# A change to a kernel

A Trainium2 kernel in raw Bass. Each change is traced through the code before it is run; then its result is given, and at the end why.

## The inputs

From the reference program:

~~~python
D_MODEL = 2048
BATCH = 1
SEQ = 256
DEPTH = 2
DEC_BATCH = 8
DEC_SEQ = 8
PAST_LEN = 2048
PAGE_SIZE = 128
N_EVEN = (DEPTH + 1) // 2
N_ODD = DEPTH // 2
NORM_EPS = 1e-5
NEG_INF = -1e30
SSD_INNER = D_MODEL
SSD_HEADDIM = 64
SSD_HEADS = SSD_INNER // SSD_HEADDIM
SSD_GROUPS = 4
SSD_STATE = 128
SSD_CONV = 4
SSD_CHUNK = 128
CONV_CH = SSD_INNER + 2 * SSD_GROUPS * SSD_STATE
SC_DIM = D_MODEL
SC_WIDTH = 3
EV_SPLITS = [SSD_INNER, CONV_CH, SSD_HEADS, SC_DIM, SC_DIM, SC_DIM, SC_DIM]
EV_IN = sum(EV_SPLITS)
EV_MIX = SSD_INNER + SC_DIM
ATT_HEADS = 16
KV_HEADS = 4
HEAD_DIM = 128
Q_PER_KV = ATT_HEADS // KV_HEADS
ATT_Q = ATT_HEADS * HEAD_DIM
ATT_KV = KV_HEADS * HEAD_DIM
ATT_IN = 2 * ATT_Q + 2 * ATT_KV
MOBA_BLOCK = 256
MOBA_TOPK = 3
MOBA_QCHUNK = 16
PAGES_PER_BLOCK = MOBA_BLOCK // PAGE_SIZE
N_MEM = 256
CA_HEADS = 4
CA_HEAD_DIM = 128
CA_W = CA_HEADS * CA_HEAD_DIM
kernel_name = 'hybrid_ssd_shortconv_moba_memxattn_step'
~~~

The reference program's inputs, by name, type and shape:

~~~text
x_prompt: float32 [1, 256, 2048]
x_sample: float32 [8, 8, 2048]
mem_prompt: float32 [1, 256, 2048]
cache_k: float32 [1, 160, 128, 4, 128]
cache_v: float32 [1, 160, 128, 4, 128]
page_table: int32 [8, 16]
state_conv: float32 [1, 8, 3, 3072]
state_ssm: float32 [1, 8, 32, 64, 128]
state_sc: float32 [1, 8, 2, 2048]
cache_mem_k: float32 [2, 8, 256, 4, 128]
cache_mem_v: float32 [2, 8, 256, 4, 128]
norm_mix_w: float32 [2, 2048]
norm_cross_w: float32 [2, 2048]
norm_mem_w: float32 [2, 2048]
final_norm_w: float32 [2048]
ev_w_in: float32 [1, 2048, 13344]
ev_conv_w: float32 [1, 4, 3072]
ev_conv_b: float32 [1, 3072]
ev_dt_bias: float32 [1, 32]
ev_a_log: float32 [1, 32]
ev_d_skip: float32 [1, 32]
ev_norm_w: float32 [1, 2048]
ev_sc_w: float32 [1, 3, 2048]
ev_w_out: float32 [1, 4096, 2048]
od_w_in: float32 [1, 2048, 5120]
od_w_out: float32 [1, 2048, 2048]
ca_w_q: float32 [2, 2048, 1024]
ca_w_kv: float32 [2, 2048, 1024]
ca_w_out: float32 [2, 512, 2048]
~~~

## The kernel

This version passes the check below. Parts that the changes do not touch are left out, as marked.

~~~python
from contextlib import ExitStack, contextmanager
import numpy as np
import concourse.bass as bass
from concourse import mybir
F32 = mybir.dt.float32
F32R = mybir.dt.float32r
I32 = mybir.dt.int32
ACT = mybir.ActivationFunctionType
ALU = mybir.AluOpType
AX = mybir.AxisListType
ds = bass.ds
D = 2048
KC = D // 128
TP = 256
NB, TS = 8, 8
TSA = NB * TS
T = TP + TSA
EPS = 1e-5
# ... lines 19 to 34 left out
VA_MIX, VA_CROSS, VA_FIN, VA_EV, VA_MEM, VA_N = 0, 32, 64, 80, 96, 128
VB_CW, VB_CB, VB_N = 0, 96, 120
# ... lines 37 to 59 left out
    col = np.arange(64)
# ... lines 61 to 71 left out
class Trunk:
    def __init__(self, nc, d):
        self.nc, self.d = nc, d
        self.src, self.through = [], []
        self.tile_bank, self.prior = [], []
        self.held = []
    def sems(self, label, names):
        made = {n: self.nc.alloc_semaphore(name=f"{label}_{n}") for n in names}
# ... lines 80 to 86 left out
    def at(self, name, kb, shape, dtype=F32):
        return self.nc.alloc_sbuf_tensor_at(name, shape, dtype, offset=BASE + int(kb * KB))
# ... lines 89 to 91 left out
        src, cols = self.src[n]
# ... lines 93 to 103 left out
    def __init__(self, e, srcs, cols=128, ntok=T, banks=(0, 1, 2, 3)):
        self.e, self.ntok, self.slots = e, ntok, len(srcs)
        self.tps = cols // 128
        self.kch = KC // self.tps
        self.slot0, self.tile0 = len(e.src), len(e.tile_bank)
        self.tiles = self.slots * self.tps
        for i, s in enumerate(srcs):
            e.src.append((s, cols))
            e.through.append(self.tile0 + (i + 1) * self.tps)
        for t in range(self.tiles):
            b = banks[t % len(banks)]
            e.prior.append(max([i for i, x in enumerate(e.tile_bank) if x == b], default=None))
            e.tile_bank.append(b)
    def bank(self, t):
        return self.e.bank[self.e.tile_bank[self.tile0 + t]]
    def parts(self, pe, t, rhs, ready=None):
# ... lines 120 to 141 left out
    def tile(self, pe, t, rhs, ready=None):
        for _ in self.parts(pe, t, rhs, ready):
            pass
# ... lines 145 to 180 left out
    def __init__(self, sem):
        self.sem, self.n = sem, 0
# ... lines 183 to 186 left out
    def hold(self, eng, n=None):
        eng.wait_ge(self.sem, self.n if n is None else n)
class Fills:
    def __init__(self, e, s, banks):
        self.e, self.s, self.banks = e, s, banks
        self.items, self.nth, self.count = [], [], {"v": 0, "s": 0}
# ... lines 193 to 199 left out
    def tensor(self, pe, f):
        nb = len(self.banks)
        _, parts, rows, _, _ = self.items[f]
        if f >= nb:
            self.out_of(pe, f - nb)
        for col, src, k, m in parts:
            t = self.e.nc.tensor.transpose(self.e.bank[self.banks[f % nb]][0:m, col:col + k], src, self.e.ident[0:k, 0:k])
        t.then_inc(self.s["turned"], 1)
    def copy(self, eng, f):
        who, _, rows, width, out = self.items[f]
        src = self.e.bank[self.banks[f % len(self.banks)]][0:rows, 0:width]
        if len(out.shape) == 3:
            src = src.rearrange("p (a b) -> p a b", a=out.shape[1])
# ... lines 213 to 216 left out
            self.e.nc.vector.tensor_copy(out, src).then_inc(self.s["out_v"], 1)
class Opening:
    SEMS = ["consts_in", "memw_in", "rows_in", "mem_in0", "mem_in1", "mem_in2", "mem_in3", "x_in", "turned", "out_v", "out_s", "mem_hi", "mem_lo", "x_hi", "x_lo",
            "mem_squares", "x_squares", "sums", "var", "std", "mem_r", "x_r", "dtw_in", "dtw", "dt_done", "dt_raw",
            "dt_turned", "dt_out", "conv_in", "sc_in", "stored", "spilled"]
    def __init__(self, e, kv):
# ... lines 223 to 225 left out
        self.rows, self.wrows = e.at("vec_rows", 204, [128, 3, 128]), e.at("mem_w_rows", 205.5, [32, 128])
# ... lines 227 to 241 left out
        rows, mr, xr = self.rows, self.mr, self.xr
# ... lines 243 to 251 left out
        for j in range(8):
            for c in self.x_of(j):
                cs = slice(128 * c, 128 * c + 128)
# ... lines 255 to 258 left out
        for j in range(8):
            self.head(*((1, j - 1) if j else (0, 7)))
            if j in (4, 5):
                c0 = 12 * (j - 4)
# ... lines 263 to 272 left out
    def sync(self, sp):
# ... lines 274 to 276 left out
        for i in range(4):
            cs = slice(512 * i, 512 * i + 512)
# ... lines 279 to 299 left out
        for layer in range(2):
# ... lines 301 to 375 left out
    def mem_high(self, act, layer, c):
        e = self.e
        e.nc.scalar.activation(self.mem_split[0][:, c, :], self.memt[:, c, :], ACT.Copy,
                               scale=e.va[:, VA_MEM + KC * layer + c:VA_MEM + KC * layer + c + 1]).then_inc(self.s["mem_hi"], 1)
# ... lines 380 to 436 left out
    def x_high(self, act, c):
        e = self.e
        e.nc.scalar.activation(e.a_split[0][:, c, :], e.xt[:, c, :], ACT.Copy,
                               scale=e.va[:, VA_MIX + c:VA_MIX + c + 1]).then_inc(self.s["x_hi"], 1)
# ... lines 441 to 479 left out
        v.tensor_scalar(self.mem_rstd[:], e.bank[7][:, 0:NM], 1.0 / D, EPS, ALU.mult, ALU.add).then_inc(s["var"], 1)
# ... lines 481 to 497 left out
                v.tensor_scalar(e.r[:], e.bank[7][:, 0:T], 1.0 / D, EPS, ALU.mult, ALU.add).then_inc(s["var"], 1)
# ... lines 499 to 527 left out
class Conv:
    PAD = CW - 1 + TP + NB * (CW - 1 + TS)
    SEMS = ["zeroed", "hist", "step", "conv_done", "silu_done", "tails"]
    def __init__(self, e, p, opening):
        self.e, self.p, self.o = e, p, opening
        self.s = e.sems("conv", self.SEMS)
        self.pad = [e.at(f"conv_pad{i}", 182 + 1.375 * i, [128, self.PAD]) for i in range(2)]
        self.y = [e.at(f"conv_y{i}", 184.75 + 1.375 * i, [128, self.PAD]) for i in range(2)]
        self.chain = Chain(self.s["step"])
    def by_batch(self, a):
        return a[:, CW - 1 + TP:self.PAD].rearrange("p (b t) -> p b t", b=NB)
    def scalar(self, act, j):
# ... lines 540 to 549 left out
        if j:
            c = j - 1
            act.wait_ge(s["conv_done"], c + 1)
            y, bias, dst = self.y[c % 2], e.vb[:, VB_CB + c:VB_CB + c + 1], e.xbc(c)
# ... lines 554 to 586 left out
class ShortConv:
    PAD = SCW - 1 + TP + NB * (SCW - 1 + TS)
    SEMS = ["zeroed", "hist", "step", "conv_done", "tails", "gate", "made"]
    def __init__(self, e, p, opening):
        self.e, self.p, self.o = e, p, opening
        self.s = e.sems("sc", self.SEMS)
        self.t1 = e.at("sc_c", 182, [128, T])
        self.pad = e.at("sc_pad", 183.25, [128, self.PAD])
        self.y = e.at("sc_y", 184.625, [128, self.PAD])
        self.u = e.at("sc_u", 186, [128, T])
        self.t2 = e.at("sc_gate", 187.25, [128, T])
        self.chain = Chain(self.s["step"])
# ... lines 599 to 632 left out
        bank, n = p.bank(t), self.PAD - SCW + 1
# ... lines 634 to 676 left out
class Scan:
# ... lines 678 to 680 left out
    SEMS = ["heads_in", "sel_in", "step", "exp_a", "minus_abs", "exped_u", "a_ready", "sums", "hi3", "lo3", "lo3_r", "dec_raw",
# ... lines 682 to 684 left out
    def __init__(self, e, opening, conv):
        nc = e.nc
        self.e, self.o, self.conv = e, opening, conv
        self.s = e.sems("scan", self.SEMS)
        ring = e.sems("scan", [f"s0_{k}{i}" for k in ("in", "stored") for i in range(4)])
        self.s0_in, self.s0_stored = [[ring[f"s0_{k}{i}"] for i in range(4)] for k in ("in", "stored")]
        self.chain = Chain(self.s["step"])
        H3 = [128, 3, SSD_HEADS]
        self.a, self.acs, self.dtd = e.at("scan_a", 200.375, H3)[:], e.at("scan_acs", 200.75, H3), e.at("scan_dtd", 201.125, H3)
        self.etot = e.at("scan_etot", 201.5, H3)
        self.etot_hp = e.at("scan_etot_hp", 201.875, [128, KC, NB])
        self.sp3 = e.at("scan_sums3", 202.375, [96, T], F32R)
        self.dhp = e.at("scan_dhp", 203.625, [128, KC])
        self.head = e.at("head_rows", 203.6875, [128, 2, SSD_HEADS])
        self.x, self.u, self.q, self.w = [e.at(f"softplus_{n}", 188 + 0.375 * i, H3) for i, n in enumerate("xuqw")]
        self.dec = e.at("scan_dec", 189.5, H3)
        self.th, self.th2 = e.at("sums_hi", 191, [96, T], F32R), e.at("sums_lo_r", 192.25, [96, T], F32R)
        self.tl = e.at("sums_lo", 193.5, [96, T])
        self.tot8 = e.at("batch_totals", 194.75, [SSD_HEADS, NB])
        self.sel = e.at("sel3", 194.875, [96, SSD_HEADS])
        self.spm, self.onesr = e.at("sums_by_head", 195.5, [96, 8, 128], F32R), e.at("ones_r", 199.5, [96, 128], F32R)
        self.drow = e.at("d_skip_row", 195.125, [128, SSD_HEADS])
        self.mx, self.ce = e.at("scan_mx", 4, [128, 8, 128]), e.at("scan_ce", 8, [128, 8, 128])
        self.s0 = [e.at(f"s0_{i}", 12 + 2 * i, [128, 4, 128]) for i in range(4)]
        self.s0t = [e.at(f"s0t_{i}", 20 + 2 * i, [128, 512]) for i in range(2)]
        self.xr, self.xd = e.at("scan_xr", 174, [128, 512]), e.at("scan_xd", 176, [128, 512])
        self.st, self.pst = e.at("scan_state", 178, [128, 512]), e.at("state_rows", 180, [128, 4, 128])
        self.bmk = e.at("b_masked", 188.5, [TSA, 4, 128])
        self.btok, self.cbm = e.at("scan_btok", 192.5, [128, 128]), e.at("scan_cbm", 193, [128, 128])
# ... lines 714 to 763 left out
    def tensor_early(self, pe, j):
        e, s, o, mm = self.e, self.s, self.o, self.e.nc.tensor.matmul
        if j == 11:
# ... lines 767 to 770 left out
            for u in range(3):
                n, tri, blk, _ = self.unit(u)
# ... lines 773 to 869 left out
    def mask(self, dve, k):
        s, (g, u) = self.s, divmod(k, 3)
        n, _, _, tok = self.unit(u)
# ... lines 873 to 876 left out
    def tensor(self, pe, kind, g, a):
        e, s, nc, mm = self.e, self.s, self.e.nc, self.e.nc.tensor.matmul
        if kind == "A":
            u, k = a, 3 * g + a
            n, tri, _, tok = self.unit(u)
# ... lines 882 to 943 left out
        if kind == "N":
# ... lines 945 to 958 left out
            for r in range(2):
                b = self.ORDER[2 * a + r]
                pe.wait_ge(s["s0t"], q + r + 1)
                for hh in range(8):
                    p0, c0 = 64 * (hh % 2), (hh // 2) * TSA + TS * b
# ... lines 964 to 966 left out
    def scalar(self, act, kind, g, a):
        e, s, f = self.e, self.s, self.e.nc.scalar.activation
        if kind == "A":
# ... lines 970 to 981 left out
            for q in range(2):
                act.wait_ge(s["spread"], 2 * k + q + 1)
                for hh in range(4):
                    h = 8 * g + 4 * q + hh
                    m = f(self.mx[0:n, 4 * q + hh, 0:n], e.bank[self.SP + q][0:n, hh * n:hh * n + n], ACT.Relu,
                          scale=-1.0, bias=self.acs[0:n, u, h:h + 1])
# ... lines 988 to 1009 left out
    def join(self, dve, g, u):
        e, s, k = self.e, self.s, 3 * g + u
        n, _, _, tok = self.unit(u)
# ... lines 1013 to 1019 left out
    def vector(self, dve, kind, g, a):
        e, s, v, h = self.e, self.s, self.e.nc.vector, self.chain
        if kind == "A":
            u, k = a, 3 * g + a
            n, tri, _, tok = self.unit(u)
# ... lines 1025 to 1080 left out
class Gate:
    SEMS = ["silu", "gated", "first", "squared", "added", "sums", "var", "std", "rstd", "normed", "y_hi", "y_lo", "ysc_hi", "ysc_lo",
            "xt_in", "step"]
    def __init__(self, e, p, scan, sc):
        self.e, self.p, self.scan, self.sc = e, p, scan, sc
        self.s = e.sems("gate", self.SEMS)
        self.rg = e.at("group_r", 144, [128, GROUPS, T])
        self.z = [e.at(f"gate_z{i}", 149 + 1.25 * i, [128, T]) for i in range(2)]
        self.sq = e.at("gate_sq", 151.5, [128, T])
        self.acc = e.at("gate_sums", 152.75, [128, T])
        self.ysc_split = [e.at("ysc_hi", 184, [128, KC, T], F32R), e.at("ysc_lo", 154, [128, KC, T], F32R)]
        self.y_split = [e.at("y_hi", 84, [128, KC, T], F32R), e.at("y_lo", 124, [128, KC, T], F32R)]
# ... lines 1093 to 1137 left out
        v.tensor_tensor(self.acc[:], self.acc[:], self.sq[:], ALU.add).then_inc(s["added"], 1)
# ... lines 1139 to 1143 left out
    def sums(self, pe, g):
# ... lines 1145 to 1151 left out
        e.nc.tensor.matmul(e.bank[6 + g % 2][:, 0:T], e.ones, self.acc[:], start=True, stop=True).then_inc(s["sums"], 1)
# ... lines 1153 to 1155 left out
        e.nc.vector.tensor_scalar(self.rg[:, g, :], e.bank[6 + g % 2][:, 0:T], 1.0 / 512, EPS, ALU.mult, ALU.add).then_inc(s["var"], 1)
# ... lines 1157 to 1181 left out
class TailRows:
    SEMS = ["turned", "out_v", "out_s", "stored"]
    def __init__(self, e, scan, conv, sc):
        self.e, self.scan, self.conv, self.sc = e, scan, conv, sc
        self.s = e.sems("tails", self.SEMS)
        self.rows = [e.at(f"tail_rows{i}", 174 + 2 * i, [27, 512]) for i in range(4)]
        self.f = Fills(e, self.s, (3, 4, 5))
        self.count = CCH // 4 + KC // 4
        for i in range(self.count):
            src, c, n = (e.tail, 4 * i, 27) if i < 6 else (e.sctail, 4 * (i - 6), 18)
            self.f.add("s", [(128 * a, src[:, c + a, :], 128, n) for a in range(4)], n, 512, self.rows[i % 4][0:n, :])
    def tensor(self, pe, i):
        if i == 0:
            pe.wait_ge(self.scan.s["pst_out"], GROUPS)
            pe.wait_ge(self.scan.s["s0t"], NB * GROUPS)
            pe.wait_ge(self.conv.s["tails"], CCH)
            pe.wait_ge(self.sc.s["tails"], KC)
        if i < self.count:
            self.f.tensor(pe, i)
# ... lines 1201 to 1207 left out
    def pool(self, pool):
        d, s = self.e.d, self.s
        for i in range(self.count):
            self.f.out_of(pool, i)
            k = "conv" if i < 6 else "sc"
            cs = slice(512 * i, 512 * i + 512) if i < 6 else slice(512 * (i - 6), 512 * (i - 6) + 512)
# ... lines 1214 to 1217 left out
class Residual:
    SEMS = ["squared", "added", "x_hi", "x_lo", "sums", "var", "std", "rstd"]
    def __init__(self, e, label, p, sq_kb, wcol=None, sums_bank=7):
        self.e, self.p, self.wcol, self.bank = e, p, wcol, sums_bank
        self.s = e.sems(label, self.SEMS)
        self.sq = [e.at(f"{label}_sq{i}", sq_kb + 1.25 * i, [128, T]) for i in range(2)]
        if wcol is not None:
            self.split = [e.at(f"{label}_x_hi", 104, [128, KC, T], F32R), e.at(f"{label}_x_lo", 184, [128, KC, T], F32R)]
    def vector(self, dve, t):
        e, p = self.e, self.p
        p.done(dve, t)
        e.nc.vector.tensor_tensor(e.xt[:, t, :], e.xt[:, t, :], p.bank(t)[:, 0:T], ALU.add).then_inc(e.bank_free, 1)
    def scalar(self, act, t):
        e, s, a = self.e, self.s, self.e.nc.scalar.activation
        act.wait_ge(e.bank_free, self.p.tile0 + t + 1)
        if self.wcol is not None:
            a(self.split[0][:, t, :], e.xt[:, t, :], ACT.Copy, scale=e.va[:, self.wcol + t:self.wcol + t + 1]).then_inc(s["x_hi"], 1)
        if t >= 3:
            act.wait_ge(s["added"], t - 2)
        a(e.squares if t == 0 else self.sq[t % 2][:], e.xt[:, t, :], ACT.Square).then_inc(s["squared"], 1)
    def vector_split(self, dve, t):
# ... lines 1239 to 1243 left out
        if t:
            dve.wait_ge(s["squared"], t + 1)
            if t > 1:
                dve.wait_ge(s["added"], t - 1)
            v.tensor_tensor(e.squares, e.squares, self.sq[t % 2][:], ALU.add).then_inc(s["added"], 1)
# ... lines 1249 to 1252 left out
    def norm_tensor(self, pe):
        e, s = self.e, self.s
        pe.wait_ge(s["added"], KC - 1)
        e.nc.tensor.matmul(e.bank[self.bank][:, 0:T], e.ones, e.squares, start=True, stop=True).then_inc(s["sums"], 1)
    def norm_var(self, dve):
        e, s = self.e, self.s
        dve.wait_ge(s["sums"], 1)
        e.nc.vector.tensor_scalar(e.r[:], e.bank[self.bank][:, 0:T], 1.0 / D, EPS, ALU.mult, ALU.add).then_inc(s["var"], 1)
    def norm_scalar(self, act):
        e, s = self.e, self.s
        act.wait_ge(s["var"], 1)
        e.nc.scalar.activation(e.r[:], e.r[:], ACT.Sqrt).then_inc(s["std"], 1)
    def norm_vector(self, dve):
        e, s = self.e, self.s
        dve.wait_ge(s["std"], 1)
        e.nc.vector.reciprocal(e.r[:], e.r[:]).then_inc(s["rstd"], 1)
        dve.wait_ge(s["rstd"], 1)
def even_layer(e, kv, p_xbc, p_sc, p_z, p_evs, p_evy):
# ... lines 1271 to 1278 left out
    res = Residual(e, "evy", p_evy, 149, VA_CROSS)
    end = p_evy.slot0 + p_evy.slots
    with nc.Block() as block:
        @block.sync
        def _(sp):
# ... lines 1284 to 1287 left out
        def _(pool):
# ... lines 1289 to 1294 left out
            pool.wait_ge(o.s["stored"], 64)
        @block.tensor
        def _(pe):
# ... lines 1298 to 1318 left out
        def _(act):
# ... lines 1320 to 1363 left out
        def _(dve):
# ... lines 1365 to 1421 left out
            for j in range(KC + 1):
                if j == 0:
                    res_s.vector(dve, KC - 1)
                    gate.y_low(dve, KC - 1)
                else:
                    res.vector(dve, j - 1)
                if j < KC:
                    e.low(dve, m + j + AHEAD)
                if j:
# ... lines 1431 to 1460 stand in the diff
    for step in steps:
        run(pe, step)
class Cross:
    SEMS = ["kr_in0", "kr_in1", "kr_in2", "vm_in", "v_in0", "v_in1", "v_in2", "turned", "turn_out", "zeroed", "q_out",
# ... lines 1465 to 1472 stand in the diff
        self.kr_in = [self.s[f"kr_in{i}"] for i in range(3)]
        self.qt, self.gt = e.at(f"{L}_q", 84, [128, CAH, T]), e.at(f"{L}_g", 89, [128, CAH, T])
        self.vm, self.km = e.at(f"{L}_vm", 94, [128, 2, 512]), e.at(f"{L}_km", 98, [128, CAH, NM])
        self.kt = [e.at(f"{L}_kt{b}", 124 + 4 * b, [128, CAH, NM]) for b in range(NB)]
        self.kr = [e.at(f"{L}_krows{i}", 156 + 4 * i, [128, 2, 512]) for i in range(3)]
        self.vr = [e.at(f"{L}_vrows{b}", kb, [128, 2, 512]) for b, kb in enumerate((168, 172, 176, 156, 160, 164, 124, 128))]
        self.qm = e.at(f"{L}_qm", 180, [128, NB, CAH, 32])
        self.p_, self.pt = e.at(f"{L}_p", 102, [128, 2, TP]), e.at(f"{L}_pt", 204, [128, 512])
        self.sp_, self.spt = e.at(f"{L}_sp", 132, [128, 2, NM]), e.at(f"{L}_spt", 134, [128, 512])
        self.orows = e.at(f"{L}_orows", 136, [128, 2, 512])
        self.split = [e.at(f"{L}_o_{p}", 140 + 5 * i, [128, CAH, T], F32R) for i, p in enumerate(("hi", "lo"))]
        self.th = [e.at(f"{L}_tanh{i}", kb, [128, T]) for i, kb in enumerate((26.5, 206.5))]
        self.nm1, self.den1, self.rec1, self.nm, self.den, self.rec = [
            e.at(f"{L}_{n}", 206 + 0.0625 * i, [128, 2]) for i, n in enumerate(("negmax1", "den1", "rec1", "negmax", "den", "rec"))]
        self.fill = {}
        for qr in range(32):
            for step in self.steps(qr):
                if step[0] in ("K", "pT", "pO", "XT", "OT"):
                    self.fill[step] = len(self.fill)
# ... lines 1492 to 1505 left out
        for b, at in enumerate((18, 18, 19, 19, 20, 20, 21, 22)):
# ... lines 1507 to 1516 left out
    def out_of(self, eng, key):
        eng.wait_ge(self.s["turn_out"], self.fill[key] + 1)
    def turned(self, eng, key):
        eng.wait_ge(self.s["turned"], self.fill[key] + 1)
# ... lines 1521 to 1525 left out
    def sync(self, sp):
        e, s, d, layer, m = self.e, self.s, self.e.d, self.layer, self.p.slot0
        rows = lambda a: a.rearrange("(t p) h n -> p t (h n)", p=128)
        def keys(c):
            if c >= 3:
                self.turned(sp, ("K", c - 3, 1))
            src = d["cache_mem_k"][layer, c - 1] if c else d["mem_k_o"][layer, 0]
            sp.dma_start(self.kr[c % 3][:], rows(src)).then_inc(self.kr_in[c % 3], 16)
        def values(b):
# ... lines 1535 to 1538 left out
            sp.dma_start(self.vr[b][:], rows(d["cache_mem_v"][layer, b])).then_inc(s[f"v_in{min(b // 3, 2)}"], 16)
        if layer:
            sp.wait_ge(e.pe_tile, self.p.tile0)
        for c in range(3):
            keys(c)
        sp.dma_start(self.vm[:], rows(d["mem_v_o"][layer, 0])).then_inc(s["vm_in"], 16)
# ... lines 1545 to 1555 left out
    def tensor(self, pe, step):
# ... lines 1557 to 1564 left out
        if kind == "pS":
            pe.wait_ge(e.bank_free, self.p.tile0 + u + 1)
# ... lines 1567 to 1601 left out
        if kind == "V":
# ... lines 1603 to 1608 left out
            for k in range(2):
                for h in range(CAH):
                    c0 = 128 * (2 * k + u // 4) + 32 * h
# ... lines 1612 to 1614 left out
        if kind == "OT":
            pe.wait_ge(s["o_rows"], u + 1)
# ... lines 1617 to 1620 left out
    def scalar(self, act, step):
# ... lines 1622 to 1626 left out
        bank = e.bank[self.TN[self.fill[step] % 3]]
        if kind == "K":
            kt = self.kt[u - 1] if u else self.km
            f(kt[:, :, 128 * a:128 * a + 128], bank[:].rearrange("p (h m) -> p h m", h=CAH), ACT.Copy).then_inc(s["turn_out"], 1)
        if kind == "pT":
            if u:
                self.turned(act, ("pO", u - 1, 0))
            f(self.pt[:], bank[:], ACT.Copy).then_inc(s["turn_out"], 1)
        if kind == "pO":
            f(self.qt[:, u, 0:TP], bank[:, 0:TP], ACT.Copy).then_inc(s["turn_out"], 1)
        if kind == "XT":
            f(self.spt[:], bank[:], ACT.Copy).then_inc(s["turn_out"], 1)
# ... lines 1639 to 1653 left out
    def rows(self, act, g):
# ... lines 1655 to 1657 left out
        self.e.nc.scalar.activation(self.orows[:, g, :], self.e.bank[self.OUT[g]][:], ACT.Copy, scale=self.rec[:, g:g + 1]).then_inc(s["o_rows"], 1)
    def gate_scalar(self, act, h):
        e, s = self.e, self.s
        act.wait_ge(e.bank_free, self.p.tile0 + CAH + h + 1)
# ... lines 1662 to 1666 left out
    def split_scalar(self, act, h):
# ... lines 1668 to 1672 left out
        else:
            act.wait_ge(s["s_gated"], 2 if h == CAH - 1 else 4)
        k, c = self.part(h)
        self.e.nc.scalar.activation(self.split[0][:, k, c], self.qt[:, k, c], ACT.Copy).then_inc(s["hi"], 1)
# ... lines 1677 to 1681 left out
    def zero(self, dve):
        dve.wait_ge(self.rin.s["added"], KC - 1)
        self.e.nc.vector.memset(self.qm[:], 0.0).then_inc(self.s["zeroed"], 1)
    def evacuate(self, dve, t):
        e, v = self.e, self.e.nc.vector
        self.p.done(dve, t)
        src = self.p.bank(t)[:, 0:T]
        if t < CAH:
            v.scalar_tensor_tensor(self.qt[:, t, :], src, QSCALE, e.r[:], ALU.mult, ALU.mult).then_inc(e.bank_free, 1)
        else:
            v.scalar_tensor_tensor(self.gt[:, t - CAH, :], src, 0.5, e.r[:], ALU.mult, ALU.mult).then_inc(e.bank_free, 1)
    def samples(self, dve):
        e, s, v = self.e, self.s, self.e.nc.vector
        dve.wait_ge(s["zeroed"], 1)
        dve.wait_ge(e.bank_free, self.p.tile0 + CAH)
# ... lines 1697 to 1703 left out
    def inverse(self, dve):
        s = self.s
        dve.wait_ge(s["exped"], 2)
        self.e.nc.vector.reciprocal(self.rec[:], self.den[:]).then_inc(s["recips"], 1)
# ... lines 1708 to 1713 left out
    def prompt_normed(self, dve, h):
        s, v = self.s, self.e.nc.vector
        dve.wait_ge(s["p_exped"], h + 1)
        v.reciprocal(self.rec1[:], self.den1[:]).then_inc(s["p_recip"], 1)
# ... lines 1718 to 1731 left out
    def gate_samples(self, dve, h0, h1):
# ... lines 1733 to 1735 left out
        for g in range(2):
# ... lines 1737 to 1740 left out
            v.tensor_tensor(x, o, gate, ALU.mult).then_inc(s["s_gated"], 1)
    def rhs(self, k):
        return self.split[0][:, k, :], self.split[1][:, k, :]
    def tensor_program(self, pe):
        p, po, rin = self.p, self.po, self.rin
        for j in range(8):
            parts = p.parts(pe, j, rin.rhs, rin.ready if j == 0 else None)
            for qi in range(4):
                weave(pe, parts, list(self.steps(4 * j + qi)), self.tensor)
            for _ in parts:
                pass
            if j == 0:
                rin.norm_tensor(pe)
        first = list(range(po.tps))
        pe.wait_ge(self.s["lo"], CAH)
# ... lines 1756 to 1763 stand in the diff
            for qi in range(4):
                qr = 4 * j + qi
                if qi == 1:
                    if j == 1:
                        rin.norm_scalar(act)
                    if 2 <= j < 6:
                        self.prompt_exps(act, j - 2)
                    if j >= 5:
# ... lines 1772 to 1774 left out
                if qr == 28:
                    self.rows(act, 0)
                    self.rows(act, 1)
                if qi == 2 and m + j + AHEAD < last:
# ... lines 1779 to 1781 left out
                if qi == 3 and j >= 5:
                    self.split_scalar(act, j - 5)
        self.split_scalar(act, CAH - 1)
        self.gate_scalar(act, 3)
        self.split_scalar(act, CAH)
        for t in range(po.tiles + 1):
            n = m + 8 + t // po.tps + AHEAD
            if t % po.tps == 0 and t < po.tiles and n < last:
# ... lines 1790 to 1795 stand in the diff
        for j in range(8):
            for qi in range(4):
                qr = 4 * j + qi
                if qi == 0:
                    if j == 1:
                        rin.norm_var(dve)
                        rin.norm_vector(dve)
                    if j:
# ... lines 1804 to 1817 left out
                if qi == 3:
                    if j == 7:
                        self.gate_samples(dve, 0, CAH - 1)
                    if m + j + AHEAD < last and j < 7:
# ... lines 1822 to 1825 left out
        self.split_vector(dve, CAH - 1)
        self.evacuate(dve, 7)
        self.gate_vector(dve, 3)
        self.gate_samples(dve, CAH - 1, CAH)
        self.split_vector(dve, CAH)
        if m + 7 + AHEAD < last:
            e.low(dve, m + 7 + AHEAD)
# ... lines 1833 to 1838 stand in the diff
            if t > 1:
                res.vector_split(dve, t - 2)
class Moba:
    SEMS = ["tables_in", "table_in", "spilled", "xt_in", "rows_stored", "step", "tanh", "gated", "q_out",
            "turned", "turn_out", "scores", "own_scores", "biased", "own_biased", "biases", "exped", "recips", "v_used", "o_ready", "o_rows",
            "p_scores", "p_biased", "p_max", "p_exped", "p_recip", "p_probs", "g_hi", "g_lo", "gs_gated", "swish", "v_late0", "v_late1"]
    BASE0, PERIOD = 40, 12
    SC, TN, MI, PR = 2, (3, 4, 5), 6, 7
    TAIL, CHUNKS, SHARED = 14, 5, 26
    def __init__(self, e, p_in, p_out, res_in):
        self.e, self.p, self.po, self.rin = e, p_in, p_out, res_in
        self.res = Residual(e, "odo", p_out, 179, VA_CROSS + KC)
        self.s = e.sems("moba", self.SEMS)
        ring = e.sems("moba", [f"{k}_in{i}" for k in "kv" for i in range(4)])
# ... lines 1853 to 1929 left out
    def out_of(self, eng, key, f=0):
        eng.wait_ge(self.s["turn_out"], self.fill[key, f] + 1)
    def turned(self, eng, key, f=0):
        eng.wait_ge(self.s["turned"], self.fill[key, f] + 1)
# ... lines 1934 to 1939 left out
    def page(self, eng, kind, Q, bi, free):
        e, U, q = self.e, Q // 4, Q % 4
        hp, b, c = U // 4, 2 * (U % 4) + bi, 2 * Q + bi
        src = e.d[f"cache_{kind}"][0].rearrange("n t h c -> n t (h c)")
        dst, sem = self.kring if kind == "k" else self.vring, self.landed(kind, Q, bi)[0]
        for g in range(4):
            page = eng.value_load(self.table[0:1, ds(b * NPG + 4 * q + g, 1)], min_val=0, max_val=src.shape[0] - 1)
            if g == 0 and free:
                eng.wait_ge(*free)
            eng.dma_start(dst[c % 4][:, g:g + 1, :], src[ds(page, 1), :, 256 * hp:256 * hp + 256].rearrange("n t c -> t n c")).then_inc(sem, 16)
    def sync(self, sp):
        e, s, d = self.e, self.s, self.e.d
        sp.wait_ge(self.rin.s["x_lo"], KC)
# ... lines 1953 to 1971 left out
    def pool(self, pool):
        e, s, d = self.e, self.s, self.e.d
        pool.wait_ge(self.rin.s["x_lo"], KC)
        pool.dma_start(e.spill, e.xt[:].rearrange("p c t -> p (c t)")).then_inc(s["spilled"], 16)
# ... lines 1976 to 1980 left out
        def store_keys(n):
            self.out_of(pool, ("rows", self.order.index(16 + n), 0))
            pool.dma_start(d["k_prompt_o"][0, 0].rearrange("(t p) h c -> p t h c", p=128)[:, :, n, :], self.krows[n % 2][:, 0:2, :]).then_inc(s["rows_stored"], 16)
            pool.dma_start(d["k_sample_o"][0].rearrange("b t h c -> (b t) h c")[:, n, :], self.krows[n % 2][0:TSA, 2, :]).then_inc(s["rows_stored"], 16)
# ... lines 1985 to 1987 left out
        for Q in range(32):
# ... lines 1989 to 1991 left out
            if Q == 31:
                self.out_of(pool, ("rows", self.order.index(23), 0))
                pool.dma_start(d["v_prompt_o"][0, 0].rearrange("(t p) h c -> p t (h c)", p=128), self.vrows[:, 0:2, :]).then_inc(s["rows_stored"], 16)
                pool.dma_start(d["v_sample_o"][0].rearrange("b t h c -> (b t) (h c)"), self.vrows[0:TSA, 2, :]).then_inc(s["rows_stored"], 16)
# ... lines 1996 to 1999 left out
        pool.dma_start(e.xt[:].rearrange("p c t -> p (c t)"), e.spill).then_inc(s["xt_in"], 16)
# ... lines 2001 to 2006 left out
    def tensor(self, pe, step):
        e, s, nc, mm = self.e, self.s, self.e.nc, self.e.nc.tensor.matmul
        kind, U, a = step
        if kind == "rows":
            n = self.order[U] - 16
            pe.wait_ge(e.bank_free, self.p.tile0 + U + 1)
            bank = self.turn_bank(pe, step)
            src = self.kt[:, n, :] if n < 4 else self.vt[n % 2]
# ... lines 2015 to 2056 left out
        if kind == "V":
# ... lines 2058 to 2060 left out
            if a < 4:
                Q = 4 * U + a
# ... lines 2063 to 2078 left out
            nc.tensor.transpose(self.turn_bank(pe, step)[:, 0:128], self.orows[:], e.ident).then_inc(s["turned"], 1)
# ... lines 2080 to 2097 left out
        if kind == "pO":
# ... lines 2099 to 2102 left out
            cs = slice(128 * (h // G4), 128 * (h // G4) + 128)
# ... lines 2104 to 2108 left out
        def bank(i=0):
# ... lines 2110 to 2214 left out
    def evacuate(self, dve, j):
# ... lines 2216 to 2218 left out
        src = p.bank(j)[:, 0:T]
# ... lines 2220 to 2228 left out
        dst = self.kt[:, n - 16, :] if n < 20 else self.vt[n % 2][:] if n < 24 else self.tb[n % 2][:]
# ... lines 2230 to 2267 left out
    def scored(self, dve, U, a):
        e, s, v, h = self.e, self.s, self.e.nc.vector, self.chain
        if a == 4:
# ... lines 2271 to 2273 left out
            v.tensor_tensor(self.pp_own[:], e.bank[self.PR][:, 128:128 + TSA], self.own[:, U, :], ALU.add).then_inc(s["own_biased"], 1)
# ... lines 2275 to 2279 left out
        bank, p = e.bank[self.SC], self.pp[n % self.CHUNKS][:]
# ... lines 2281 to 2290 left out
    def inverse(self, dve, U):
        s, v, h = self.s, self.e.nc.vector, self.chain
        dve.wait_ge(s["exped"], 9 * U + 9)
        if U:
            dve.wait_ge(s["o_rows"], U)
        h.put(v.tensor_reduce(self.den1[:], self.den[:], AX.X, ALU.add))
        h.hold(dve)
        v.reciprocal(self.rec[:], self.den1[:]).then_inc(s["recips"], 1)
    def unit_out(self, dve, U):
# ... lines 2300 to 2304 left out
        v.tensor_scalar(self.orows[:], e.bank[self.MI][:, 0:128], self.rec[:], None, ALU.mult).then_inc(s["o_rows"], 1)
# ... lines 2306 to 2311 left out
        bank = e.bank[self.PR]
# ... lines 2313 to 2319 left out
    def prompt_normed(self, dve, h):
        s, v = self.s, self.e.nc.vector
        dve.wait_ge(s["p_exped"], h + 1)
        v.reciprocal(self.rec1[:], self.den2[:]).then_inc(s["p_recip"], 1)
# ... lines 2324 to 2328 left out
    def tensor_program(self, pe):
        p, po, rin, n = self.p, self.po, self.rin, len(self.order)
        for j in range(n):
            parts = p.parts(pe, j, rin.rhs, rin.ready if j == 0 else None)
# ... lines 2333 to 2343 left out
        for j in range(1, KC):
            po.tile(pe, j, self.rhs)
    def scalar_program(self, act):
        e, rin, res, m, n = self.e, self.rin, self.res, self.p.slot0, len(self.order)
# ... lines 2348 to 2381 left out
    def vector_program(self, dve):
        e, rin, res, m, n = self.e, self.rin, self.res, self.p.slot0, len(self.order)
# ... lines 2384 to 2422 left out
        for j in range(KC + 1):
# ... lines 2424 to 2434 left out
            if j:
                res.vector_split(dve, j - 1)
def later_layers(e, cross, moba, last):
    with e.nc.Block() as block:
        @block.sync
        def _(sp):
            cross[0].sync(sp)
            moba.sync(sp)
            cross[1].sync(sp)
            last.sync(sp)
        block.gpsimd(moba.pool)
        @block.tensor
        def _(pe):
# ... lines 2448 to 2454 stand in the diff
            moba.scalar_program(act)
            cross[1].scalar_program(act)
            last.scalar(act)
        @block.vector
        def _(dve):
            cross[0].vector_program(dve)
            moba.vector_program(dve)
# ... lines 2462 to 2502 stand in the diff
        e.const = e.at("const", 0, [128, C_N])
        e.ident = e.const[:, C_ID:C_ID + 128]
        e.ones = e.const[:, C_ONE:C_ONE + 128]
        e.va, e.vb, e.vc = e.at("va", 2.375, [128, VA_N]), e.at("vb", 2.875, [128, VB_N]), e.at("vc", 3.375, [128, VC_N])
        e.xt = e.at("xt", 4, [128, KC, T])
        token_sums = e.at("squares", 24, [128, T])
        e.squares = token_sums[:]
# ... lines 2510 to 2521 left out
        e.bank = [ctx.enter_context(nc.psum_tensor(f"bank{i}", [128, 512], F32)) for i in range(8)]
        sem = lambda n: ctx.enter_context(nc.semaphore(n))
        e.pe_tile, e.bank_free, e.w_hi, e.w_lo = [sem(n) for n in ("pe_tile", "bank_free", "w_hi", "w_lo")]
# ... lines 2525 to 2529 left out
        p_sc = Proj(e, columns(w_ev, [OFF_SC + D * q + 128 * i for i in range(KC) for q in (1, 2, 0, 3)]), banks=(0, 1))
        p_z = Proj(e, columns(w_ev, wide(OFF_Z, 16)), banks=(0, 1))
        p_evs = Proj(e, columns(d["ev_w_out"][0][D:2 * D, :], wide(0, 16)), banks=(0, 1))
        p_evy = Proj(e, columns(d["ev_w_out"][0][0:D, :], wide(0, 16)), banks=(0, 1))
        p_xq, p_xo = [None, None], [None, None]
        p_xq[0] = Proj(e, columns(d["ca_w_q"][0], wide(0, 8)), banks=(0, 1))
        p_xo[0] = Proj(e, wide_columns(d["ca_w_out"][0]), cols=512, banks=(0, 6, 5, 7))
        p_od = Proj(e, columns(d["od_w_in"][0], [128 * n for n in (16, 17, *range(8), 20, 21, 18, 19, *range(8, 16), 22, 23, *range(24, 40))]), banks=(0, 1))
        p_odo = Proj(e, columns(d["od_w_out"][0], wide(0, 16)), banks=(0, 1))
        p_xq[1] = Proj(e, columns(d["ca_w_q"][1], wide(0, 8)), banks=(0, 1))
        p_xo[1] = Proj(e, wide_columns(d["ca_w_out"][1]), cols=512, banks=(0, 6, 5, 7))
# ... lines 2541 to 2548 stand in the diff
         ("sc_prompt_o", (1, 1, SCW - 1, D)),
         ("mem_k_o", (2, 1, NM, CAH, DH)), ("mem_v_o", (2, 1, NM, CAH, DH)),
         ("k_sample_o", (1, NB, TS, KVH, DH)), ("v_sample_o", (1, NB, TS, KVH, DH)),
         ("conv_sample_o", (1, NB, CW - 1, CONV_CH)), ("ssm_sample_o", (1, NB, SSD_HEADS, HD, NST)),
         ("sc_sample_o", (1, NB, SCW - 1, D))]
def kernel(**inputs):
    import numpy as _np
# ... lines 2556 to 2560 left out
    d = {k: nc.dram_tensor(f"in_{k}", v.shape, mybir.dt.from_np(v.dtype), kind="ExternalInput").ap()
         for k, v in arrays.items()}
    for name, shape in _OUTS:
# ... lines 2564 to 2567 left out
~~~

## The check

Each version is built for the chip and then run in the instruction-level simulator with its race detector on. The run must end, and the outputs must be finite and agree with the reference within bounds. A version can fail by a data race, a semaphore race, a deadlock, NaN or inf, wrong values, a read of memory that it has not written, or a refusal by the build. The simulator fills memory that was never written with NaN and refuses most reads of bytes that still belong to an earlier tile.

## Change 1, to the kernel above

~~~diff
--- before.py
+++ after.py
@@ -1431,30 +1431,6 @@
                     res.vector_split(dve, j - 1)
     e.retire(res.s)
     return res
-def transposes(e, s, fills, arrivals={}):
-    nc = e.nc
-    evac = ("evac_v", "evac_s")
-    def tensor(pe):
-        for f, (parts, rows, _, _) in enumerate(fills):
-            for name, value in arrivals.get(f, ()):
-                pe.wait_ge(s[name], value)
-            if f >= 8:
-                pe.wait_ge(s[evac[f % 2]], (f - 8) // 2 + 1)
-            for col, src, k, m in parts:
-                t = nc.tensor.transpose(e.bank[f % 8][0:m, col:col + k], src, e.ident[0:k, 0:k])
-            t.then_inc(s["turned"], 1)
-    def copies(eng, par):
-        for f, (_, rows, width, out) in enumerate(fills):
-            if f % 2 == par:
-                eng.wait_ge(s["turned"], f + 1)
-                src = e.bank[f % 8][0:rows, 0:width]
-                if len(out.shape) == 3:
-                    src = src.rearrange("p (a b) -> p a b", a=out.shape[1])
-                if par:
-                    nc.scalar.activation(out, src, ACT.Copy).then_inc(s["evac_s"], 1)
-                else:
-                    nc.vector.tensor_copy(out, src).then_inc(s["evac_v"], 1)
-    return tensor, copies
 def weave(pe, parts, steps, run):
     for _ in range(12):
         next(parts, None)
@@ -1465,8 +1441,8 @@
             "p_scores", "p_max", "p_exped", "p_recip", "p_probs", "scores", "negmax", "exped", "recips", "used", "o_rows", "o_turned",
             "tanh", "swish", "gated", "s_gated", "hi", "lo"]
     TN, PS, SS, OUT = (3, 4, 5), 2, 6, (7, 2)
-    def __init__(self, e, layer, p_q, p_out, res_in, wcol):
-        self.e, self.layer, self.p, self.po, self.rin = e, layer, p_q, p_out, res_in
+    def __init__(self, e, layer, p_q, p_out, res_in, wcol, final=None):
+        self.e, self.layer, self.p, self.po, self.rin, self.final = e, layer, p_q, p_out, res_in, final
         self.res = Residual(e, f"xo{layer}", p_out, 152.5, wcol, sums_bank=4 if wcol is None else 7)
         L = f"x{layer}"
         self.s = e.sems(L, self.SEMS)
@@ -1756,8 +1732,12 @@
         po.begin(pe, first, list(range(CAH - 1)), self.rhs)
         pe.wait_ge(self.s["lo"], CAH + 1)
         po.end(pe, first, [CAH - 1], self.rhs)
-        for t in range(po.tps, po.tiles):
-            po.tile(pe, t, self.rhs)
+        for t in range(po.tiles):
+            if t >= po.tps:
+                po.tile(pe, t, self.rhs)
+            if self.final and t >= po.tps - 1:
+                for c in range(0 if t == po.tps - 1 else t, t + 1):
+                    self.final.after_tile(pe, c, self)
     def scalar_program(self, act):
         e, po, rin, res, m, last = self.e, self.po, self.rin, self.res, self.p.slot0, len(self.e.src)
         for j in range(8):
@@ -1790,6 +1770,8 @@
                 e.high(act, n)
             if t:
                 res.scalar(act, t - 1)
+            if t and self.final:
+                self.final.scalar_tile(act, t - 1)
     def vector_program(self, dve):
         e, po, rin, res, m, last = self.e, self.po, self.rin, self.res, self.p.slot0, len(self.e.src)
         self.zero(dve)
@@ -1833,6 +1815,8 @@
         for t in range(po.tiles + 2):
             if 1 <= t <= po.tiles:
                 res.vector(dve, t - 1)
+                if self.final:
+                    self.final.vector_tile(dve, t - 1)
             n = m + 8 + t // po.tps + AHEAD
             if t % po.tps == 0 and t < po.tiles and n < last:
                 e.low(dve, n)
@@ -2448,7 +2432,7 @@
             cross[0].tensor_program(pe)
             moba.tensor_program(pe)
             cross[1].tensor_program(pe)
-            last.tensor(pe)
+            last.tensor(pe, cross[1].res, cross[1])
         @block.scalar
         def _(act):
             cross[0].scalar_program(act)
@@ -2462,41 +2446,104 @@
             cross[1].vector_program(dve)
             last.vector(dve)
 class Final:
-    SEMS = ["normed", "turned", "evac_v", "evac_s", "stored"]
-    def __init__(self, e, res):
-        self.e, self.res = e, res
+    SEMS = ["scaled", "turned", "out_v", "out_s", "sums", "ones", "var", "std", "recip", "done_v", "done_s", "stored"]
+    LAG, BANKS, SUMS = 2, (1, 2, 3), 4
+    PIECES = (("v", 0, 0, 512), ("v", 0, 512, 1536), ("s", 0, 1536, 2048), ("v", 1, 0, 1536), ("s", 1, 1536, 2048),
+              ("s", 2, 1536, 2048), ("s", 2, 0, 1536))
+    def __init__(self, e):
+        self.e = e
         self.s = e.sems("final", self.SEMS)
-        self.rows = e.at("y_rows", 124, [128, 3, D])
-        fills = []
-        for c in range(0, KC, 4):
-            for u in range(3):
-                n = 128 if u < 2 else TSA
-                fills.append(([(128 * a, e.xt[:, c + a, 128 * u:128 * u + n], 128, n) for a in range(4)], n, 512, self.rows[0:n, u, 128 * c:128 * c + 512]))
-        self.turn, self.copies = transposes(e, self.s, fills, {3 * g: [("normed", 4 * g + 4)] for g in range(4)})
-    def tensor(self, pe):
-        self.res.norm_tensor(pe)
-        self.turn(pe)
+        self.rows = e.at("y_rows", 100, [128, 3, D])
+        self.xw = [e.at(f"y_scaled{i}", 184 + 1.25 * i, [128, T]) for i in range(4)]
+        self.r = e.at("y_rstd", 189, [128, 3])
+    def size(self, u):
+        return 128 if u < 2 else TSA
+    def scale(self, act, c):
+        e, s = self.e, self.s
+        if c >= 4:
+            act.wait_ge(s["turned"], c - 3)
+        e.nc.scalar.activation(self.xw[c % 4][:], e.xt[:, c, :], ACT.Copy, scale=e.va[:, VA_FIN + c:VA_FIN + c + 1]).then_inc(s["scaled"], 1)
+    def turn(self, pe, c, cross):
+        e, s = self.e, self.s
+        g, q = divmod(c, 4)
+        if c == 0:
+            pe.wait_ge(e.bank_free, cross.p.tile0 + 8)
+            pe.wait_ge(cross.s["o_rows"], 2)
+            pe.wait_ge(cross.s["s_gated"], 4)
+        elif q == 0:
+            pe.wait_ge(s["out_v"], g)
+            pe.wait_ge(s["out_s"], 2 * g)
+        pe.wait_ge(s["scaled"], c + 1)
+        for u in range(3):
+            n = self.size(u)
+            t = e.nc.tensor.transpose(e.bank[self.BANKS[u]][0:n, 128 * q:128 * q + 128], self.xw[c % 4][:, 128 * u:128 * u + n], e.ident)
+        t.then_inc(s["turned"], 1)
+    def out_scalar(self, act, g):
+        e, s = self.e, self.s
+        act.wait_ge(s["turned"], 4 * g + 4)
+        for u in (0, 2):
+            n = self.size(u)
+            e.nc.scalar.activation(self.rows[0:n, u, 512 * g:512 * g + 512], e.bank[self.BANKS[u]][0:n, :], ACT.Copy).then_inc(s["out_s"], 1)
+    def out_vector(self, dve, g):
+        e, s = self.e, self.s
+        dve.wait_ge(s["turned"], 4 * g + 4)
+        e.nc.vector.tensor_copy(self.rows[:, 1, 512 * g:512 * g + 512], e.bank[self.BANKS[1]][:]).then_inc(s["out_v"], 1)
+    def after_tile(self, pe, t, cross):
+        if t >= self.LAG:
+            self.turn(pe, t - self.LAG, cross)
+    def scalar_tile(self, act, t):
+        self.scale(act, t)
+        if t % 4 == 1 and t > 1:
+            self.out_scalar(act, t // 4 - 1)
+    def vector_tile(self, dve, t):
+        if t % 4 == 1 and t > 1:
+            self.out_vector(dve, t // 4 - 1)
+    def tensor(self, pe, res, cross):
+        e, s = self.e, self.s
+        pe.wait_ge(res.s["added"], KC - 1)
+        for u in range(3):
+            n = self.size(u)
+            m = e.nc.tensor.matmul(e.bank[self.SUMS][0:n, u:u + 1], e.squares[:, 128 * u:128 * u + n], e.ones[:, 0:1], start=True, stop=True)
+        m.then_inc(s["sums"], 1)
+        self.turn(pe, KC - 1, cross)
     def vector(self, dve):
-        e = self.e
-        self.res.norm_var(dve)
-        self.res.norm_vector(dve)
-        for c in range(KC):
-            x = e.xt[:, c, :]
-            e.nc.vector.scalar_tensor_tensor(x, x, e.va[:, VA_FIN + c:VA_FIN + c + 1], e.r[:], ALU.mult, ALU.mult).then_inc(self.s["normed"], 1)
-        self.copies(dve, 0)
+        e, s, v = self.e, self.s, self.e.nc.vector
+        v.memset(self.r[:], 1.0).then_inc(s["ones"], 1)
+        dve.wait_ge(s["ones"], 1)
+        dve.wait_ge(s["sums"], 1)
+        bank = e.bank[self.SUMS]
+        v.tensor_scalar(self.r[:, 0:2], bank[:, 0:2], 1.0 / D, EPS, ALU.mult, ALU.add)
+        v.tensor_scalar(self.r[0:TSA, 2:3], bank[0:TSA, 2:3], 1.0 / D, EPS, ALU.mult, ALU.add).then_inc(s["var"], 1)
+        dve.wait_ge(s["std"], 1)
+        v.reciprocal(self.r[:], self.r[:]).then_inc(s["recip"], 1)
+        dve.wait_ge(s["recip"], 1)
+        dve.wait_ge(s["out_s"], 6)
+        for who, u, c0, c1 in self.PIECES:
+            if who == "v":
+                n, x = self.size(u), self.rows[0:self.size(u), u, c0:c1]
+                v.tensor_scalar(x, x, self.r[0:n, u:u + 1], None, ALU.mult).then_inc(s["done_v"], 1)
     def scalar(self, act):
-        self.res.norm_scalar(act)
-        self.copies(act, 1)
+        e, s = self.e, self.s
+        act.wait_ge(s["var"], 1)
+        e.nc.scalar.activation(self.r[:], self.r[:], ACT.Sqrt).then_inc(s["std"], 1)
+        act.wait_ge(s["turned"], KC)
+        act.wait_ge(s["recip"], 1)
+        for who, u, c0, c1 in self.PIECES:
+            if who == "s":
+                n, x = self.size(u), self.rows[0:self.size(u), u, c0:c1]
+                src = e.bank[self.BANKS[u]][0:n, :] if c0 == 1536 else x
+                e.nc.scalar.activation(x, src, ACT.Copy, scale=self.r[0:n, u:u + 1]).then_inc(s["done_s"], 1)
     def sync(self, sp):
-        s, d, rows = self.s, self.e.d, self.rows
-        for g in range(4):
-            done = 3 * g + 3
-            sp.wait_ge(s["evac_v"], (done + 1) // 2)
-            sp.wait_ge(s["evac_s"], done // 2)
-            cs = slice(512 * g, 512 * g + 512)
-            sp.dma_start(d["y_prompt_o"][0].rearrange("(u p) n -> p u n", p=128)[:, :, cs], rows[:, 0:2, cs]).then_inc(s["stored"], 16)
-            sp.dma_start(d["y_sample_o"].rearrange("b t n -> (b t) n")[:, cs], rows[0:TSA, 2, cs]).then_inc(s["stored"], 16)
-        sp.wait_ge(s["stored"], 16 * 8)
+        s, d, count = self.s, self.e.d, {"v": 0, "s": 0}
+        prompt = d["y_prompt_o"][0].rearrange("(u p) n -> p u n", p=128)
+        sample = d["y_sample_o"].rearrange("b t n -> (b t) n")
+        for who, u, c0, c1 in self.PIECES:
+            count[who] += 1
+            sp.wait_ge(s["done_" + who], count[who])
+            n = self.size(u)
+            dst = prompt[:, u, c0:c1] if u < 2 else sample[:, c0:c1]
+            sp.dma_start(dst, self.rows[0:n, u, c0:c1]).then_inc(s["stored"], 16)
+        sp.wait_ge(s["stored"], 16 * len(self.PIECES))
 def build(nc, d):
     e = Trunk(nc, d)
     with ExitStack() as ctx:
@@ -2541,8 +2588,9 @@
         res = even_layer(e, kv, p_xbc, p_sc, p_z, p_evs, p_evy)
         x0 = Cross(e, 0, p_xq[0], p_xo[0], res, VA_MIX + KC)
         moba = Moba(e, p_od, p_odo, x0.res)
-        x1 = Cross(e, 1, p_xq[1], p_xo[1], moba.res, None)
-        later_layers(e, (x0, x1), moba, Final(e, x1.res))
+        last = Final(e)
+        x1 = Cross(e, 1, p_xq[1], p_xo[1], moba.res, None, last)
+        later_layers(e, (x0, x1), moba, last)
 _OUTS = [("y_prompt_o", (1, TP, D)), ("y_sample_o", (NB, TS, D)),
          ("k_prompt_o", (1, 1, TP, KVH, DH)), ("v_prompt_o", (1, 1, TP, KVH, DH)),
          ("conv_prompt_o", (1, 1, CW - 1, CONV_CH)), ("ssm_prompt_o", (1, 1, SSD_HEADS, HD, NST)),
~~~

### Trace

1. Hunks in order, no judgement.
- `transposes` goes; its only printed user is the old `Final`.
- `Cross.__init__` gains `final=None` and stores it.
- `Cross.tensor_program`: the output-tile loop now starts at 0 and calls `final.after_tile(pe, c, self)` from `t = po.tps - 1` on.
- `scalar_program` calls `scalar_tile(act, t - 1)`; `vector_program` calls `vector_tile(dve, t - 1)`.
- `later_layers` passes `cross[1].res, cross[1]` to `last.tensor`.
- `Final` is rewritten: semaphores scaled, turned, out_v, out_s, sums, ones, var, std, recip, done_v, done_s, stored; PSUM banks 1, 2, 3 for turns and 4 for sums; `y_rows` at 100, `y_scaled` at 184 to 189, `y_rstd` at 189.
- `build` makes `Final` before `x1` and hands it over.

2. Names. Do removed pieces leave a dangling wait? The `normed`, `evac_v` and `evac_s` semaphores were waited on in the old `Final` and `transposes` only, and both go together. The x1 residual no longer gets `norm_tensor`, `norm_var` and so on; `Final` uses its own sums, var, std. `cross[0]` has `final=None`, so each `if` skips it. The sizes `size(u)` are 128, 128, 64. Nothing hangs over from the removal.

3. Buffer `y_rows`: 3 * 2048 * 4 bytes = 24 KiB, so 100 to 124. Residents in cross[1]: `km` 98 to 102, `p_` 102 to 104, and the incoming x_hi split (`moba.res`) 104 to 124. Could a reader still be active? The first writes are `out_scalar(0)` and `out_vector(0)`, both behind `turned >= 4`. The PE issues turn 3 after all query projections, prompt and sample steps. The Trainium skill states that MATMULs complete in program order, so those PE reads are over. Closed by `wait_ge(s["turned"], 4 * g + 4)`.

4. Buffer `xw`: four of 1.25 KiB, 184 to 189, and `r` at 189, over the incoming x_lo split 184 to 204. `qm` ends at 184. The first write is `scale(act, 0)`, after `res.scalar(act, 0)` has waited on `bank_free >= po.tile0 + 1`. That tile was evacuated after its PE group ended, and the PE group follows every x_lo read. Ordered. Reuse: scale c waits `turned >= c - 3`; at c = 4 this is 1, meaning turn 0, the last user of slot 0. Right so long as turns are in index order without gaps.

5. Banks. Output tiles use 0, 6, 5, 7, query tiles 0 and 1. Turn 0 writes banks 1, 2, 3. Bank 1: `bank_free >= p.tile0 + 8` covers all eight query evacuations. Bank 2: `o_rows >= 2` covers the OUT[1] read. Bank 3 (a TN bank): `s_gated >= 4` covers the sample gating, two increments in each of two `gate_samples` calls. Bank 4: sums wait on `added >= 15`, as the residual with `sums_bank=4` did, and DVE reaches that point after its gating work. Later groups: q == 0 at c = 4, 8, 12 waits `out_v >= g` and `out_s >= 2g`, matching one and two increments per group.

6. Operands. Transposes take `xw[...]` as [128, n] with the full identity and write [n, 128] fp32: legal. The sums matmul has a stationary [128, n] and a moving [128, 1], output [n, 1]: legal. `r` is filled with 1.0 before the 64-row third column is written, so Sqrt and reciprocal over all of it read written bytes. The first of two `tensor_scalar` writes has no increment; the second, in the same strict FIFO queue, increments `var`. They touch disjoint columns and ACT waits on the later one.

7. Now the PE counting. `wide(0, 8)` style queries have 8 tiles; the output projection has cols=512, tps = 4, and `added` to KC - 1 implies 16 tiles. The loop is `for t in range(po.tiles)`, t = 0..15. At t = 3, c runs 0..3, and `after_tile` does `if t >= self.LAG: self.turn(pe, t - self.LAG, cross)` with LAG = 2. So c = 0, 1 nothing; c = 2 gives turn 0; c = 3 gives turn 1. At t = 4, c = 4 gives turn 2. Middle trip t = 10: turn 8. Last trip t = 15: turn 13. Total in the loop: turns 0 to 13, fourteen increments of `turned`.

8. Is the middle live? Turn 4, after tile 6, needs out_v 1 and out_s 2, made at tile index 5 (`t % 4 == 1`), which need turned 4, i.e. turn 3, issued after tile 5. Turn 8, after tile 10, needs results of index 9, which need turned 8: turn 7, after tile 9. Turn 12, after tile 14, needs index 13, which needs turn 11, after tile 13. ACT's scale 15 needs turned 12. All reached, no cycle.

9. What follows the loop on PE? `last.tensor` performs the three sums matmuls, then `self.turn(pe, KC - 1, cross)`, which is turn 15 alone. Who performs turn 14? With LAG 2 the loop ended at 13, and no other printed call to `turn` exists. So turn 14 is never issued. Turn 15 waits only for `scaled >= 16`, which arrives, and increments `turned` to 15.

10. Consumers. `Final.scalar` does `act.wait_ge(s["turned"], KC)`, i.e. 16. The maximum is 15. Can anything else increment it? Only `t.then_inc(s["turned"], 1)` in `turn`, once per call. ACT therefore stops there, after issuing its Sqrt. DVE goes on: `std`, `recip`, `out_s >= 6` are met (groups 0 to 2 by ACT), and its three pieces finish. SP stores both first v pieces, then waits `done_s >= 1`, which ACT never gives.

11. Could another fault come sooner? DVE's in-place pieces on rows u = 0 are ordered by `out_s >= 6`; those on u = 1 read its own copies, and PE's turn 12 waited on out_v 3 before the sums that DVE waited for. The missing columns 256 to 383 of group 3's bank region are read only by the ACT pieces behind the blocked wait, so wrong or stale data is never consumed.

12. Weighing: the accesses in steps 3 to 6 are ordered on the printed lines. The certain fault is the missing turn 14: fifteen increments against a wait for sixteen, on every schedule. The forecast is a hang, with ACT stuck on `turned` and SP stuck on `done_s`.

Verdict before the run: it deadlocks (chance of passing: 3 in 100).

### Result

The version deadlocked.

~~~text
DeadlockException: Deadlock detected!
simulate(): machine quiescent with 5 timeline(s) still parked — deadlock:
  Core 0: ACT is stuck at I-30207 (EventSemaphore, just before kernel.py:2535): final_turned (Sem195) is 15 and must be >= 16. Everything found on this core that adds to it has run; PE I-28801 (Matmult, kernel.py:2479) is the last in program order.
  Core 0: PL is stuck at I-31884 (EventSemaphore, just after kernel.py:1984): barrier_Pool_Activation_PE_DVE_SP_gather (Sem96) is 2 and must be >= 4. SP I-31881 (Drain, just after kernel.py:2545) would add 1, but comes 6 instructions after I-18298, where SP is stuck; 1 more instruction would add to it.
  Core 0: DVE is stuck at I-31880 (EventSemaphore, just after kernel.py:2524): barrier_Pool_Activation_PE_DVE_SP_release (Sem97) is 0 and must be >= 1. PL I-31885 (EventSemaphore) would add 4, but comes 1 instruction after I-31884, where PL is stuck.
  Core 0: PE is stuck at I-31878 (EventSemaphore, just after kernel.py:2479): barrier_Pool_Activation_PE_DVE_SP_release (Sem97) is 0 and must be >= 1. PL I-31885 (EventSemaphore) would add 4, but comes 1 instruction after I-31884, where PL is stuck.
  Core 0: SP is stuck at I-18298 (DMACopy, kernel.py:2545): final_done_s (Sem204) is 0 and must be >= 1. ACT I-30208 (Activation, kernel.py:2535) would add 1, but comes 1 instruction after I-30207, where ACT is stuck; 3 more instructions would add to it.
~~~

## Trying a fix

Step 9 found this fault: turn 14 has no caller. The message confirms steps 7 and 10: `final_turned` is 15 against ACT's 16, and SP's `final_done_s` 0 follows. The repair must issue both turns that `LAG` leaves behind, so `Final.tensor` should loop over them.

~~~diff
--- before.py
+++ after.py
@@ -2506,5 +2506,6 @@
             m = e.nc.tensor.matmul(e.bank[self.SUMS][0:n, u:u + 1], e.squares[:, 128 * u:128 * u + n], e.ones[:, 0:1], start=True, stop=True)
         m.then_inc(s["sums"], 1)
-        self.turn(pe, KC - 1, cross)
+        for c in range(KC - self.LAG, KC):
+            self.turn(pe, c, cross)
     def vector(self, dve):
         e, s, v = self.e, self.s, self.e.nc.vector
~~~

The loop issues turns 14 and 15, so `turned` reaches 16. Turn 14 needs only `scaled` at 15, and ACT's scale 14 needs `turned` at 11, so no cycle arises. No memory is added. The risk lies in what the stall hid: four ACT pieces, five stores and the values. ACT's reads of its own rows follow `out_s` 6 through turn 12 and `turned`, so a pass is likely. Chance of passing: 93 in 100.

The patched version passed the check.

The run confirms that the added turn completes the program with the outputs within bounds; the patched version was not run on a chip. The patch cures the fault, since turn 14 also writes the missing columns. The loop puts turn 14 behind the `added` wait and the sums matmuls, which it does not need.

## Why change 1 failed

The deciding rule, that a wait needs as many increments as it names, comes from the code and the message. Before the change, `for f, (parts, rows, _, _) in enumerate(fills)` issued every transpose group in one loop, and `copies` waited for `f + 1` over the same list, so no index could fall between two places. A chip would hang too: the Trainium skill's page "Debugging Trainium Hangs" lists unsatisfiable semaphore waits as a cause.

The trace in hindsight. Steps 7, 9 and 10 decided it, and they hold; step 10 also named the waits of ACT and SP correctly. The pass of the patched version, which keeps the addresses, banks and waits of steps 3 to 6, agrees in the simulator with their closing. Step 3 leaned on left-out bodies of the prompt and sample steps for the earlier readers of 98 to 104, and step 5 on the partly left-out body of `gate_samples` for bank 3, without saying so. Step 12 therefore went too far when it called all the accesses of steps 3 to 6 ordered on the printed lines.

To carry over. When work is made to lag behind a loop by L trips, list the indices issued inside the loop and after it: the tail must issue all L missing ones, and the total must reach what the final wait names.
